# A change to a kernel

A Trainium2 kernel in Tile. Each change is traced through the code before it is run; then its result is given, and at the end why.

## The inputs

From the reference program:

~~~python
D_MODEL = 1024
BATCH = 1
SEQ = 256
DEPTH = 1
ATTN_HEADS = 8
HEAD_DIM = D_MODEL // 16
ATTN_WIDTH = ATTN_HEADS * HEAD_DIM
ROPE_DIM = HEAD_DIM // 4
ROPE_THETA = 500000.0
MOBA_BLOCK = 256
MOBA_TOP_K = 3
QUERY_CHUNK = 64
POOL_WINDOWS = (2, 4, 8, 16)
POOL_GROUPS = len(POOL_WINDOWS)
POOL_WIDTH = D_MODEL // 2
POOL_GROUP_DIM = POOL_WIDTH // POOL_GROUPS
N_BRANCHES = 2
IN_WIDTH = 3 * ATTN_WIDTH + POOL_WIDTH + N_BRANCHES * D_MODEL
D_FF = 2816
CONV_WIDTH = 3
EPS = 1e-6
NEG_INF = -1e30
kernel_name = "hybrid_moba_pool_convffn"
_drawn_inputs = setup_inputs
def setup_inputs(seed: int = 0) -> dict:
    key = jax.random.key(seed)
    ks = jax.random.split(key, 17)
    L = DEPTH
    f32 = jnp.float32
    def nrm(k, shape, scale):
        return jax.random.normal(k, shape, f32) * scale
    return {
        "x": nrm(ks[0], (BATCH, SEQ, D_MODEL), 1.0),
        "norm_mix_g": 1.0 + nrm(ks[1], (L, D_MODEL), 0.02),
        "w_in": nrm(ks[2], (L, D_MODEL, IN_WIDTH), D_MODEL ** -0.5),
        "b_gate": nrm(ks[3], (L, N_BRANCHES * D_MODEL), 0.1),
        "q_norm_g": 1.0 + nrm(ks[4], (L, HEAD_DIM), 0.02),
        "k_norm_g": 1.0 + nrm(ks[5], (L, HEAD_DIM), 0.02),
        "w_pool": nrm(ks[6], (L, POOL_GROUPS, POOL_GROUP_DIM, POOL_GROUP_DIM), POOL_GROUP_DIM ** -0.5),
        "pool_scale": 1.0 + nrm(ks[7], (L, POOL_WIDTH), 0.1),
        "w_branch_attn": nrm(ks[8], (L, ATTN_WIDTH, D_MODEL), ATTN_WIDTH ** -0.5),
        "w_branch_pool": nrm(ks[9], (L, POOL_WIDTH, D_MODEL), POOL_WIDTH ** -0.5),
        "w_out": nrm(ks[10], (L, D_MODEL, D_MODEL), D_MODEL ** -0.5),
        "norm_ffn_g": 1.0 + nrm(ks[11], (L, D_MODEL), 0.02),
        "w_up": nrm(ks[12], (L, D_MODEL, 2 * D_FF), D_MODEL ** -0.5),
        "conv_w": nrm(ks[13], (L, CONV_WIDTH, 2 * D_FF), CONV_WIDTH ** -0.5),
        "conv_b": nrm(ks[14], (L, 2 * D_FF), 0.02),
        "w_down": nrm(ks[15], (L, D_FF, D_MODEL), D_FF ** -0.5),
    }
def setup_inputs(seed=0):
    import zlib
    import numpy as np
    out = dict(_drawn_inputs(seed))
    spreads = {}
    factors = {'norm_mix_g': 4.839,
     'b_gate': 3.091,
     'q_norm_g': 8.0,
     'k_norm_g': 8.0,
     'norm_ffn_g': 4.003,
     'conv_b': 4.211}
    for name, (base, spread) in spreads.items():
        noise = np.random.default_rng([zlib.crc32(name.encode()), seed]).standard_normal(out[name].shape)
        drawn = base * np.exp(spread * noise) if base else spread * noise
        out[name] = __import__('jax').numpy.asarray(drawn.astype(out[name].dtype))
    for name, factor in factors.items():
        out[name] = (out[name] * factor).astype(out[name].dtype)
    return out
~~~

## The kernel

This version passes the check below.

~~~python
from contextlib import ExitStack
import concourse.bass as bass
import concourse.tile as tile
from concourse import mybir
from concourse.masks import make_identity
from concourse._compat import with_exitstack
F32 = mybir.dt.float32
F32R = mybir.dt.float32r
AF = mybir.ActivationFunctionType
ALU = mybir.AluOpType
AX = mybir.AxisListType
P = 128
S = 256
NT = S // P
D = 1024
KD = D // P
H = 8
DH = 64
AW = H * DH
KA = AW // P
PW = 512
NG = 4
WINDOWS = (2, 4, 8, 16)
FF = 2816
KF = FF // P
ROPE = 16
HALF = ROPE // 2
EPS = 1e-6
NEG = -1e30
CH = 2048
C_FFN = 0
C_BG = C_FFN + KD
C_PS = C_BG + 2 * KD
C_CW = C_PS + NG
C_CB = C_CW + 3 * 2 * KF
C_QG = C_CB + 2 * KF
C_KG = C_QG + DH
C_COS = C_KG + DH
C_SIN = C_COS + NT * ROPE
C_END = C_SIN + NT * ROPE
LAG = 3
WARM = 10
AHEAD = 5
@with_exitstack
def hybrid_layer_kernel(ctx: ExitStack, tc: tile.TileContext, xT_d, gmix_d, par_d, wqkv_d, wpg_d,
                        wpool_d, wba_d, wbp_d, wout_d, wup_d, wdn_d, out_d):
    nc = tc.nc
    const = ctx.enter_context(tc.tile_pool(name="const", bufs=1))
    raw_p = ctx.enter_context(tc.tile_pool(name="raw", bufs=4))
    whi_p = ctx.enter_context(tc.tile_pool(name="whi", bufs=4))
    wlo_p = ctx.enter_context(tc.tile_pool(name="wlo", bufs=4))
    act = ctx.enter_context(tc.tile_pool(name="act", bufs=1))
    mm = ctx.enter_context(tc.tile_pool(name="mm", bufs=4, space=bass.MemoryType.PSUM))
    ps2 = ctx.enter_context(tc.tile_pool(name="ps2", bufs=2, space=bass.MemoryType.PSUM))
    mixer = ExitStack()
    tmp = mixer.enter_context(tc.tile_pool(name="tmp", bufs=2))
    def bank(name):
        return mm.tile([P, 512], F32, tag="mm", name=name)
    def high(hi, src, scale=1.0):
        nc.scalar.activation(hi, src, AF.Copy, scale=scale)
    def low(lo, hi, src, scale=None):
        if scale is None:
            nc.vector.tensor_tensor(lo, src, hi.bitcast(F32), ALU.subtract)
        else:
            nc.vector.scalar_tensor_tensor(lo, src, scale, hi.bitcast(F32), ALU.mult, ALU.subtract)
    def mm3(out, st, mv, start, stop, **kw):
        (sh, sl), (mh, ml) = st, mv
        nc.tensor.matmul(out, sh, mh, start=start, stop=False, **kw)
        nc.tensor.matmul(out, sh, ml, start=False, stop=False, **kw)
        nc.tensor.matmul(out, sl, mh, start=False, stop=stop, **kw)
    order = [("q", wqkv_d[c]) for c in range(2)] + [("k", wqkv_d[2 + c]) for c in range(2)]
    order += [("v", wqkv_d[4 + c]) for c in range(2)] + [("p", wpg_d[c]) for c in range(2)]
    order += [("g", wpg_d[2 + c]) for c in range(6)] + [("pool", wpool_d)]
    order += [("g", wpg_d[2 + c]) for c in range(6, KD)]
    order += [("bp", wbp_d[c]) for c in range(2)] + [("ba", wba_d[c]) for c in range(2)]
    order += [("o", wout_d[c]) for c in range(4)]
    for i in range(KF):
        order.append(("up", wup_d[i]))
        if i >= LAG and (i - LAG) % 2 == 0:
            order.append(("dn", wdn_d[(i - LAG) // 2]))
    order += [("dn", wdn_d[c]) for c in range((KF - LAG + 1) // 2, KF // 2)]
    raws, his, los = {}, {}, {}
    loaded = [0]
    def load(parts=1, between=None):
        c = loaded[0]
        if c == len(order):
            return
        loaded[0] += 1
        name, src = order[c]
        n = src.shape[-1]
        raws[c] = raw_p.tile([P, CH], F32, tag="raw", name=f"raw_{name}{c}")
        cuts = [i * n // parts for i in range(parts + 1)] if isinstance(parts, int) else parts
        for i in range(len(cuts) - 1):
            if between:
                between(i)
            nc.sync.dma_start(out=raws[c][:, cuts[i]:cuts[i + 1]], in_=src[:, cuts[i]:cuts[i + 1]])
    pieces = []
    for c, (name, src) in enumerate(order):
        n, parts = src.shape[-1], 4 if name == "q" else 2 if src.shape[-1] == CH else 1
        pieces += [(c, slice(i * n // parts, (i + 1) * n // parts), i == 0, i == parts - 1) for i in range(parts)]
    at = [0, 0]
    def next_high():
        if at[0] < len(pieces):
            c, sl, first, _ = pieces[at[0]]
            at[0] += 1
            if first:
                his[c] = whi_p.tile([P, CH], F32R, tag="whi", name=f"hi_{order[c][0]}{c}")
                los[c] = wlo_p.tile([P, CH], F32R, tag="wlo", name=f"lo_{order[c][0]}{c}")
            high(his[c][:, sl], raws[c][:, sl])
    def next_low():
        if at[1] < at[0]:
            c, sl, _, last = pieces[at[1]]
            at[1] += 1
            low(los[c][:, sl], his[c][:, sl], raws[c][:, sl])
            if last:
                load()
    used = [0]
    def ahead(upto=0):
        next_high()
        next_low()
        if at[1] - sum(p[0] < used[0] for p in pieces) < upto:
            next_high()
            next_low()
    def chunk(name):
        c = used[0]
        used[0] += 1
        assert order[c][0] == name and all(p[0] > c for p in pieces[at[1]:]), (name, order[c][0])
        print("lead", name, c, [p[0] for p in pieces[:at[1]]].count(c+1), at[1]-len([p for p in pieces if p[0]<c]))
        return his[c], los[c]
    ones = const.tile([P, P], F32, name="ones")
    nc.vector.memset(ones, 1.0)
    gmix = const.tile([P, KD], F32, name="gmix")
    nc.scalar.dma_start(out=gmix, in_=gmix_d)
    xT = act.tile([P, KD, S], F32, name="xT")
    xhi = act.tile([P, KD, S], F32R, tag="xhi", name="xhi")
    xlo = act.tile([P, KD, S], F32R, tag="xlo", name="xlo")
    par = const.tile([P, C_END], F32, name="par")
    scrap = const.tile([P, 1], F32, name="scrap")
    nc.scalar.activation(scrap, ones[:, 0:1], AF.Copy)
    XC = ([0, 512, 1024, 2048], [0, 1024, 2048])
    for c in range(2):
        def with_x(i):
            sl = slice(4 * c + XC[c][i] // 512, 4 * c + XC[c][i + 1] // 512)
            nc.sync.dma_start(out=xT[:, sl, :], in_=xT_d[:, sl, :])
        load(XC[c], with_x)
    load(2)
    nc.sync.dma_start(out=par, in_=par_d)
    load()
    warm = bank("ps_warm")
    for i in range(WARM):
        nc.tensor.matmul(warm[:, 0:P], ones, ones, start=True, stop=True)
    ident = const.tile([P, P], F32, name="ident")
    make_identity(nc, ident)
    mhalf = const.tile([P, H], F32, name="mhalf")
    nc.gpsimd.memset(mhalf, -0.5)
    mask = const.tile([P, 3, P], F32, name="mask")
    nc.gpsimd.memset(mask, 0.0)
    nc.gpsimd.affine_select(out=mask[:, 1:3, :], in_=mask[:, 1:3, :], compare_op=ALU.is_ge, fill=NEG,
                            base=0, pattern=[[0, 2], [-1, P]], channel_multiplier=1)
    rcnt = const.tile([P, 16], F32, name="rcnt")
    nc.gpsimd.iota(rcnt, pattern=[[1, 16]], base=1, channel_multiplier=0,
                   allow_small_or_imprecise_dtypes=True)
    ssum = tmp.tile([P, S], F32, tag="ssum", bufs=1, name="ssum")
    for k in range(KD):
        if k == 0:
            nc.vector.tensor_scalar(xhi[:, k, :], xT[:, k, :], gmix[:, k:k + 1], None, op0=ALU.mult)
        else:
            high(xhi[:, k, :], xT[:, k, :], gmix[:, k:k + 1])
        low(xlo[:, k, :], xhi[:, k, :], xT[:, k, :], gmix[:, k:k + 1])
        ahead()
        if k == 0:
            nc.gpsimd.tensor_tensor(ssum, xT[:, 0, :], xT[:, 0, :], ALU.mult)
        else:
            s1 = tmp.tile([P, S], F32, tag="pl", name=f"s1_{k}")
            nc.gpsimd.tensor_tensor(s1, xT[:, k, :], xT[:, k, :], ALU.mult)
            nc.gpsimd.tensor_tensor(ssum, ssum, s1, ALU.add)
    nc.vector.reciprocal(rcnt, rcnt)
    R1 = const.tile([P, S], F32, name="R1")
    rtok1 = const.tile([P, NT], F32, name="rtok1")
    R2 = const.tile([P, S], F32, name="R2")
    rtok2 = const.tile([P, NT], F32, name="rtok2")
    diag = const.tile([P, NT, P], F32, name="diag")
    def token_rms(pr, ss, rtok, name):
        for t in range(NT):
            nc.tensor.matmul(pr[:, t:t + 1], ss[:, t * P:(t + 1) * P], ones[:, 0:1], start=True, stop=True)
        v = const.tile([P, NT], F32, name=f"var_{name}")
        nc.vector.tensor_scalar(v, pr[:, 0:NT], 1.0 / D, EPS, op0=ALU.mult, op1=ALU.add)
        nc.gpsimd.tensor_tensor(rtok, v, mhalf[:, 0:NT], ALU.pow)
    def diagonal(rtok):
        for t in range(NT):
            nc.vector.tensor_scalar(diag[:, t, :], ident, rtok[:, t:t + 1], None, op0=ALU.mult)
    def spread_rms(pb, R):
        nc.tensor.matmul(pb, ones, diag.rearrange("p t c -> p (t c)"), start=True, stop=True)
        nc.vector.tensor_copy(R, pb)
    qkT = act.tile([P, 2, KA, S], F32, tag="qk", name="qkT")
    qT, kT = qkT[:, 0], qkT[:, 1]
    vn = act.tile([P, 2 * NT, AW], F32, tag="v", name="vn")
    def project(name, hook):
        pt = [bank(f"ps_{name}{t}") for t in range(NT)]
        for k in range(KD):
            if k % 4 == 0:
                hi, lo = chunk(name)
            sl = slice((k % 4) * 512, (k % 4 + 1) * 512)
            for sx, wx in ((xhi, hi), (xlo, hi), (xhi, lo)):
                for t in range(NT):
                    nc.tensor.matmul(pt[t], sx[:, k, t * P:(t + 1) * P], wx[:, sl], start=k == 0 and sx is xhi and wx is hi,
                                     stop=k == KD - 1 and wx is lo)
            hook(k)
        return pt
    def norm_evacuate(pt, t, gcol, name):
        r = rtok1[:, t:t + 1]
        g = par[:, None, gcol:gcol + DH].to_broadcast([P, H, DH])
        p3 = pt.rearrange("p (h d) -> p h d", d=DH)
        qg = tmp.tile([P, 2, 3 * P], F32, tag="big", bufs=4, name=f"qg_{name}{t}")
        qg = qg.rearrange("p a b -> p (a b)")[:, 0:AW].rearrange("p (h d) -> p h d", d=DH)
        q2 = tmp.tile([P, H, DH], F32, tag="q2", bufs=1, name=f"q2_{name}{t}")
        nc.scalar.activation(q2, p3, AF.Square, scale=r)
        nc.vector.scalar_tensor_tensor(qg, p3, r, g, ALU.mult, ALU.mult)
        ss = tmp.tile([P, H], F32, tag="ss", name=f"ss_{name}{t}")
        nc.vector.tensor_reduce(ss, q2, axis=AX.X, op=ALU.add)
        nc.vector.tensor_scalar(ss, ss, 1.0 / DH, EPS, op0=ALU.mult, op1=ALU.add)
        rh = tmp.tile([P, H], F32, tag="rh", name=f"rh_{name}{t}")
        nc.gpsimd.tensor_tensor(rh, ss, mhalf[:, 0:H], ALU.pow)
        nc.gpsimd.tensor_tensor(qg, qg, rh[:, :, None].to_broadcast([P, H, DH]), ALU.mult)
        cos = par[:, None, C_COS + t * ROPE:C_COS + (t + 1) * ROPE].to_broadcast([P, H, ROPE])
        sin = par[:, None, C_SIN + t * ROPE:C_SIN + (t + 1) * ROPE]
        ta = tmp.tile([P, H, ROPE], F32, tag="ropea", name=f"ra_{name}{t}")
        tb = tmp.tile([P, H, ROPE], F32, tag="ropeb", name=f"rb_{name}{t}")
        nc.gpsimd.tensor_tensor(ta, qg[:, :, 0:ROPE], cos, ALU.mult)
        nc.gpsimd.tensor_tensor(tb[:, :, 0:HALF], qg[:, :, HALF:ROPE],
                                sin[:, :, 0:HALF].to_broadcast([P, H, HALF]), ALU.mult)
        nc.gpsimd.tensor_tensor(tb[:, :, HALF:ROPE], qg[:, :, 0:HALF],
                                sin[:, :, HALF:ROPE].to_broadcast([P, H, HALF]), ALU.mult)
        nc.gpsimd.tensor_tensor(qg[:, :, 0:ROPE], ta, tb, ALU.add)
        return qg
    def to_heads(qg, t, dst, name):
        pq = bank(f"ps_t{name}{t}")
        flat = qg.rearrange("p h d -> p (h d)")
        for j in range(KA):
            nc.tensor.transpose(pq[:, j * P:(j + 1) * P], flat[:, j * P:(j + 1) * P], ident)
        nc.scalar.activation(dst[:, :, t * P:(t + 1) * P], pq.rearrange("p (j c) -> p j c", c=P), AF.Copy)
    def on_q(k):
        if k % 2 == 1:
            next_high()
            if k > 1:
                next_low()
    def on_k(k):
        if k == 0:
            stat.append(ps2.tile([P, 2, 512], F32, tag="ps2", name="ps_n1"))
            token_rms(stat[0][:, 0, :], ssum, rtok1, "n1")
        if k % 2 == 1:
            ahead()
        if k == 1:
            diagonal(rtok1)
            qg.append(norm_evacuate(ptq[0], 0, C_QG, "q"))
        if k == 3:
            qg.append(norm_evacuate(ptq[1], 1, C_QG, "q"))
        if k == 5:
            spread_rms(stat[0][:, 1, 0:S], R1)
    def on_v(k):
        if k % 2 == 1:
            ahead()
        if k == 1:
            kg.append(norm_evacuate(ptk[0], 0, C_KG, "k"))
        if k == 3:
            kg.append(norm_evacuate(ptk[1], 1, C_KG, "k"))
    qg, kg, stat = [], [], []
    ptq = project("q", on_q)
    ptk = project("k", on_k)
    ptv = project("v", on_v)
    for t in range(NT):
        nc.scalar.activation(vn[:, t, :], ptv[t], AF.Copy, scale=rtok1[:, t:t + 1])
    for t in range(NT):
        to_heads(qg[t], t, qT, "q")
    due = {}
    clock = [0]
    def later(n, fn, *args):
        due.setdefault(clock[0] + n, []).append((fn, args))
    def tick():
        clock[0] += 1
        for fn, args in due.pop(clock[0], []):
            fn(*args)
    def feature_tile(w, c, name):
        hi, lo = w
        ps = bank(f"ps_{name}")
        for k in range(KD):
            sl = slice(k * 256 + c * P, k * 256 + (c + 1) * P)
            mm3(ps[:, 0:S], (hi[:, sl], lo[:, sl]), (xhi[:, k, :], xlo[:, k, :]), k == 0, k == KD - 1)
        return ps
    poolh = act.tile([P, NG, S], F32R, tag="poolh", name="poolh")
    pooll = act.tile([P, NG, S], F32R, tag="pooll", name="pooll")
    PAD = 16
    def pool_group(g, ps):
        w = WINDOWS[g]
        u = tmp.tile([P, PAD + S], F32, tag="pu", name=f"pu{g}")
        nc.gpsimd.memset(u[:, 0:PAD], 0.0)
        nc.vector.tensor_tensor(u[:, PAD:], ps[:, 0:S], R1, ALU.mult)
        cur, step = u, 1
        while step < w:
            nxt = tmp.tile([P, PAD + S], F32, tag=f"pw{step % 3}", bufs=2, name=f"pw{g}_{step}")
            nc.gpsimd.tensor_copy(nxt[:, 0:step], cur[:, 0:step])
            nc.gpsimd.tensor_tensor(nxt[:, step:], cur[:, step:], cur[:, 0:PAD + S - step], ALU.add)
            cur, step = nxt, 2 * step
        later(2, pool_mean, g, u, cur)
    def pool_mean(g, u, cur):
        w = WINDOWS[g]
        pl = tmp.tile([P, S], F32, tag="pl", name=f"pl{g}")
        nc.vector.scalar_tensor_tensor(pl, cur[:, PAD:], 1.0 / w, u[:, PAD:], ALU.mult, ALU.subtract)
        fix = tmp.tile([P, 16], F32, tag="fix", name=f"fix{g}")
        nc.vector.tensor_tensor(fix[:, 0:w - 1], cur[:, PAD:PAD + w - 1], rcnt[:, 0:w - 1], ALU.mult)
        nc.vector.tensor_tensor(pl[:, 0:w - 1], fix[:, 0:w - 1], u[:, PAD:PAD + w - 1], ALU.subtract)
        high(poolh[:, g, :], pl)
        later(1, low, pooll[:, g, :], poolh[:, g, :], pl)
    for b in range(2):
        w = chunk("p")
        for c in range(2):
            ps = feature_tile(w, c, f"u{b}{c}")
            tick()
            ahead()
            pool_group(2 * b + c, ps)
        if b == 0:
            for t in range(NT):
                to_heads(kg[t], t, kT, "k")
    ath = act.tile([P, KA, S], F32R, tag="ath", name="ath")
    atl = act.tile([P, KA, S], F32R, tag="atl", name="atl")
    gates = act.tile([P, 2 * KD, S], F32, name="gates")
    def scores(hp):
        ps = ps2.tile([P, 2, 512], F32, tag="ps2", name=f"ps_s{hp}")
        for j in range(2):
            rows = slice(j * DH, (j + 1) * DH)
            nc.tensor.matmul(ps[:, j, 0:S], qT[rows, hp, P:S], kT[rows, hp, :], start=True, stop=True)
            nc.tensor.matmul(ps[:, j, S:S + P], qT[rows, hp, 0:P], kT[rows, hp, 0:P], start=True, stop=True)
        sm = tmp.tile([P, 2, 3 * P], F32, tag="big", bufs=4, name=f"sm{hp}")
        nc.vector.tensor_tensor(sm, ps[:, :, 0:3 * P],
                                mask.rearrange("p a b -> p (a b)")[:, None, :].to_broadcast([P, 2, 3 * P]), ALU.add)
        mx = tmp.tile([P, 2, 2], F32, tag="mx", name=f"mx{hp}")
        nc.vector.tensor_reduce(mx[:, 1, :], sm[:, :, 0:S], axis=AX.X, op=ALU.max)
        nc.vector.tensor_reduce(mx[:, 0, :], sm[:, :, S:3 * P], axis=AX.X, op=ALU.max)
        nc.vector.tensor_scalar(mx, mx, -(DH ** -0.5), None, op0=ALU.mult)
        sums = tmp.tile([P, 2, 2], F32, tag="sums", name=f"sums{hp}")
        for j in range(2):
            for t, cols in ((1, slice(0, S)), (0, slice(S, 3 * P))):
                nc.scalar.activation(sm[:, j, cols], sm[:, j, cols], AF.Exp, bias=mx[:, t, j:j + 1],
                                     scale=DH ** -0.5, accum_out=sums[:, t, j:j + 1])
        later(3, weigh, hp, sm, sums)
    def weigh(hp, sm, sums):
        pp = ps2.tile([P, 2, 512], F32, tag="ps2", name=f"ps_p{hp}")
        for j in range(2):
            for b in range(3):
                nc.tensor.transpose(pp[:, j, b * P:(b + 1) * P], sm[:, j, b * P:(b + 1) * P], ident)
        rs = tmp.tile([P, 2, 2], F32, tag="rs", name=f"rs{hp}")
        nc.vector.reciprocal(rs, sums)
        pT = tmp.tile([P, 2, 3 * P], F32, tag="big", bufs=4, name=f"pT{hp}")
        nc.scalar.activation(pT, pp[:, :, 0:3 * P], AF.Copy)
        later(1, values, hp, pT, rs)
    def values(hp, pT, rs):
        po = bank(f"ps_o{hp}")
        pov = po[:, 0:2 * P].rearrange("p (t j d) -> p t j d", t=2, j=2)
        for j in range(2):
            h = 2 * hp + j
            cs = slice(h * DH, (h + 1) * DH)
            nc.tensor.matmul(pov[:, 0, j, :], pT[:, j, S:3 * P], vn[:, 0, cs], start=True, stop=True)
            nc.tensor.matmul(pov[:, 1, j, :], pT[:, j, 0:P], vn[:, 0, cs], start=True, stop=False)
            nc.tensor.matmul(pov[:, 1, j, :], pT[:, j, P:S], vn[:, 1, cs], start=False, stop=True)
        an = tmp.tile([P, 2, 2, DH], F32, tag="an", name=f"an{hp}")
        nc.vector.tensor_tensor(an, pov, rs[:, :, :, None].to_broadcast([P, 2, 2, DH]), ALU.mult)
        later(1, heads_out, hp, an)
    def heads_out(hp, an):
        pa = bank(f"ps_a{hp}")
        for t in range(NT):
            nc.tensor.transpose(pa[:, t * P:(t + 1) * P], an[:, t].rearrange("p j d -> p (j d)"), ident)
        high(ath[:, hp, :], pa[:, 0:S])
        low(atl[:, hp, :], ath[:, hp, :], pa[:, 0:S])
    def sigmoids(*fs):
        for f in fs:
            nc.scalar.activation(gates[:, f, :], gates[:, f, :], AF.Sigmoid, bias=par[:, C_BG + f:C_BG + f + 1])
    def pool_maps():
        wph, wpl = chunk("pool")
        for i in range(2):
            pm = bank(f"ps_m{i}")
            for g in (2 * i, 2 * i + 1):
                sl = slice(g * P, (g + 1) * P)
                mm3(pm[:, (g % 2) * S:(g % 2 + 1) * S], (wph[:, sl], wpl[:, sl]),
                    (poolh[:, g, :], pooll[:, g, :]), True, True)
            later(1 + i, pool_scaled, i, pm)
    def pool_scaled(i, pm):
        for g in (2 * i, 2 * i + 1):
            o = pm[:, (g % 2) * S:(g % 2 + 1) * S]
            high(poolh[:, g, :], o, par[:, C_PS + g:C_PS + g + 1])
        for g in (2 * i, 2 * i + 1):
            o = pm[:, (g % 2) * S:(g % 2 + 1) * S]
            low(pooll[:, g, :], poolh[:, g, :], o, par[:, C_PS + g:C_PS + g + 1])
    for n in range(2 * KD):
        if n % 4 == 0:
            scores(n // 4)
        if n == 12:
            pool_maps()
            ahead()
        b, c = n // 2, n % 2
        if c == 0:
            w = chunk("g")
        ps = feature_tile(w, c, f"g{n}")
        tick()
        ahead(AHEAD if n % 2 else 0)
        nc.vector.tensor_tensor(gates[:, n, :], ps[:, 0:S], R1, ALU.mult)
        if n == 2 * KD - 2:
            sigmoids(*range(KD, n + 1))
    sigmoids(2 * KD - 1)
    def branch(src, oph, opl, j, w):
        hi, lo = w
        ps = bank(f"ps_b{src}{j}")
        for k in range(4):
            sl = slice(k * 512 + (j % 4) * P, k * 512 + (j % 4 + 1) * P)
            mm3(ps[:, 0:S], (hi[:, sl], lo[:, sl]), (oph[:, k, :], opl[:, k, :]), k == 0, k == 3)
        return ps
    for j in range(KD):
        if j % 4 == 0:
            w = chunk("bp")
        ps = branch("p", poolh, pooll, j, w)
        if j % 2 == 1:
            tick()
            ahead()
        if j in (4, 6):
            ahead()
        sigmoids(j)
        nc.vector.tensor_tensor(gates[:, KD + j, :], ps[:, 0:S], gates[:, KD + j, :], ALU.mult)
    mixer.close()
    tmp = ctx.enter_context(tc.tile_pool(name="ffn", bufs=2))
    mh = act.tile([P, KD, S], F32R, tag="qk", name="mh")
    ml = act.tile([P, KD, S], F32R, tag="v", name="ml")
    pend = []
    for j in range(KD):
        if j % 4 == 0:
            w = chunk("ba")
        ps = branch("a", ath, atl, j, w)
        if j in (1, 3):
            ahead()
        nc.vector.tensor_tensor(gates[:, j, :], ps[:, 0:S], gates[:, j, :], ALU.mult)
        nc.gpsimd.tensor_tensor(gates[:, j, :], gates[:, j, :], gates[:, KD + j, :], ALU.add)
        high(mh[:, j, :], gates[:, j, :])
        if j:
            low(ml[:, j - 1, :], mh[:, j - 1, :], gates[:, j - 1, :])
    low(ml[:, KD - 1, :], mh[:, KD - 1, :], gates[:, KD - 1, :])
    hhi = act.tile([P, KD, S], F32R, tag="xhi", name="hhi")
    hlo = act.tile([P, KD, S], F32R, tag="xlo", name="hlo")
    ss2 = tmp.tile([P, S], F32, tag="ss2", bufs=1, name="ss2")
    def tile_part(w, opers, c, ps, ks):
        hi, lo = w
        oph, opl = opers
        for k in ks:
            sl = slice(k * 256 + c * P, k * 256 + (c + 1) * P)
            mm3(ps[:, 0:S], (hi[:, sl], lo[:, sl]), (oph[:, k, :], opl[:, k, :]), k == 0, k == KD - 1)
    def residual(j, ps):
        nc.vector.tensor_tensor(xT[:, j, :], ps[:, 0:S], xT[:, j, :], ALU.add)
        high(hhi[:, j, :], xT[:, j, :], par[:, C_FFN + j:C_FFN + j + 1])
        s2 = tmp.tile([P, S], F32, tag="s2", name=f"s2_{j}")
        nc.scalar.activation(s2, xT[:, j, :], AF.Square)
        if j == 0:
            nc.gpsimd.tensor_copy(ss2, s2)
        else:
            nc.gpsimd.tensor_tensor(ss2, ss2, s2, ALU.add)
        low(hlo[:, j, :], hhi[:, j, :], xT[:, j, :], par[:, C_FFN + j:C_FFN + j + 1])
    for b in range(4):
        w = chunk("o")
        ps = [bank(f"ps_out{b}{c}") for c in range(2)]
        if b == 0:
            for ks in (range(KD - 1), range(KD - 1, KD)):
                for c in range(2):
                    tile_part(w, (mh, ml), c, ps[c], ks)
            ahead()
            residual(0, ps[0])
            ahead()
            residual(1, ps[1])
        else:
            for c in range(2):
                tile_part(w, (mh, ml), c, ps[c], range(KD))
                ahead()
                residual(2 * b + c, ps[c])
    acch, accl = {}, {}
    def taps(u, f, c):
        cw = [par[:, C_CW + j * 2 * KF + f:C_CW + j * 2 * KF + f + 1] for j in range(3)]
        nc.vector.scalar_tensor_tensor(c[:, 1:S], u[:, 0:S - 1], cw[1], c[:, 1:S], ALU.mult, ALU.add)
        nc.vector.scalar_tensor_tensor(c[:, 2:S], u[:, 0:S - 2], cw[0], c[:, 2:S], ALU.mult, ALU.add)
    def normed(ps, f, name):
        u = tmp.tile([P, S], F32, tag="u", bufs=4, name=f"u_{name}")
        nc.vector.tensor_tensor(u, ps[:, 0:S], R2, ALU.mult)
        c = tmp.tile([P, S], F32, tag="cv", bufs=5, name=f"c_{name}")
        cw = par[:, C_CW + 2 * 2 * KF + f:C_CW + 2 * 2 * KF + f + 1]
        nc.scalar.activation(c, u, AF.Identity, scale=cw, bias=par[:, C_CB + f:C_CB + f + 1])
        return u, c
    def gate_done(i, uc):
        taps(uc[0], i, uc[1])
        nc.scalar.activation(uc[1], uc[1], AF.Silu)
    def value_done(i, g, uc):
        taps(uc[0], KF + i, uc[1])
        nc.vector.tensor_tensor(uc[1], g[1], uc[1], ALU.mult)
        acch[i] = tmp.tile([P, S], F32R, tag="ah", bufs=LAG + 2, name=f"ah{i}")
        accl[i] = tmp.tile([P, S], F32R, tag="al", bufs=LAG + 2, name=f"al{i}")
        high(acch[i], uc[1])
        return uc[1]
    acc = []
    wd = {}
    def down(i, ms):
        if i % 2 == 0 and i // 2 not in wd:
            wd[i // 2] = chunk("dn")
        hi, lo = wd[i // 2]
        for m in ms:
            sl = slice((i % 2) * D + m * P, (i % 2) * D + (m + 1) * P)
            o = acc[m // 4][:, (m // 2) % 2, (m % 2) * S:(m % 2 + 1) * S]
            first = i == 0 and m % 2 == 0
            nc.tensor.matmul(o, hi[:, sl], acch[i], start=first, stop=False, skip_group_check=True)
            nc.tensor.matmul(o, hi[:, sl], accl[i], start=False, stop=False, skip_group_check=True)
            nc.tensor.matmul(o, lo[:, sl], acch[i], start=False, stop=i == KF - 1, skip_group_check=True)
    def finish(i, act_i):
        low(accl[i], acch[i], act_i)
    def up_tile(w, c, i):
        ps = bank(f"ps_up{i}_{c}")
        tile_part(w, (hhi, hlo), c, ps, range(KD))
        return ps
    w0 = chunk("up")
    ps0 = [bank(f"ps_up0_{c}") for c in range(2)]
    for ks in (range(KD - 1), range(KD - 1, KD)):
        for c in range(2):
            tile_part(w0, (hhi, hlo), c, ps0[c], ks)
    stat = ps2.tile([P, 2, 512], F32, tag="ps2", name="ps_n2")
    token_rms(stat[:, 0, :], ss2, rtok2, "n2")
    ahead()
    w = chunk("up")
    ps = [bank("ps_up1_0")]
    tile_part(w, (hhi, hlo), 0, ps[0], range(4))
    diagonal(rtok2)
    spread_rms(stat[:, 1, 0:S], R2)
    tile_part(w, (hhi, hlo), 0, ps[0], range(4, KD))
    ug = normed(ps0[0], 0, "g0")
    uv = normed(ps0[1], KF, "v0")
    gate_done(0, ug)
    done = value_done(0, ug, uv)
    for i in range(1, KF):
        if i > 1:
            w = chunk("up")
            ps = [up_tile(w, 0, i)]
        ug = normed(ps[0], i, f"g{i}")
        if i > 1:
            ahead()
        finish(i - 1, done)
        ps.append(up_tile(w, 1, i))
        uv = normed(ps[1], KF + i, f"v{i}")
        gate_done(i, ug)
        ahead()
        if i >= LAG:
            if i == LAG:
                acc += [ps2.tile([P, 2, 512], F32, tag="ps2", name=f"ps_d{n}") for n in range(2)]
            down(i - LAG, range(KD))
            ahead(AHEAD)
        done = value_done(i, ug, uv)
    finish(KF - 1, done)
    for i in range(KF - LAG, KF - 2):
        down(i, range(KD))
        ahead()
        ahead()
    for b in (0, 2, 1, 3):
        for i in (KF - 2, KF - 1):
            down(i, (2 * b, 2 * b + 1))
        o = tmp.tile([P, 2, S], F32, tag="o", bufs=2, name=f"o{b}")
        nc.vector.tensor_tensor(o, acc[b // 2][:, b % 2, :].rearrange("p (a s) -> p a s", a=2),
                                xT[:, 2 * b:2 * b + 2, :], ALU.add)
        nc.sync.dma_start(out=out_d[:, 2 * b:2 * b + 2, :], in_=o)
    last = {}
    for i in nc.cur_bb.bb.instructions:
        if i.engine in last:
            tc.add_manual_dep(i, last[i.engine].name,
                              mybir.DependencyInfo(mybir.DependencyClass.NoSync, mybir.DependencyReason.DATA),
                              reason="program order")
        last[i.engine] = i
def _tiles(np, w, cols):
    k, n = w.shape
    return w.reshape(k // P, P, n // cols, cols).transpose(2, 1, 0, 3)
def _layout(np, x, norm_mix_g, w_in, b_gate, q_norm_g, k_norm_g, w_pool, pool_scale, w_branch_attn,
            w_branch_pool, w_out, norm_ffn_g, w_up, conv_w, conv_b, w_down):
    def cols(v):
        return v.reshape(-1, P).T
    def every(v):
        return np.broadcast_to(v.reshape(1, -1), (P, v.size))
    w_in = w_in[0]
    wqkv = _tiles(np, w_in[:, :3 * AW], 512).reshape(3, P, 2, CH).transpose(0, 2, 1, 3).reshape(6, P, CH)
    wpg = _tiles(np, w_in[:, 3 * AW:], 256).reshape(-1, P, CH)
    up = w_up[0].reshape(D, 2, KF, P).transpose(0, 2, 1, 3).reshape(D, 2 * FF)
    f = np.float32
    inv = np.power(f(500000.0), -(np.arange(HALF, dtype=f) / f(HALF))).astype(f)
    ang = np.arange(S, dtype=f)[:, None] * inv[None, :]
    cos, sin = np.cos(ang).astype(f), np.sin(ang).astype(f)
    cc = np.concatenate([cos, cos], 1).reshape(NT, P, ROPE).transpose(1, 0, 2).reshape(P, -1)
    ss = np.concatenate([-sin, sin], 1).reshape(NT, P, ROPE).transpose(1, 0, 2).reshape(P, -1)
    par = np.concatenate([cols(norm_ffn_g[0]), cols(b_gate[0]), cols(pool_scale[0]),
                          cols(conv_w[0]), cols(conv_b[0]),
                          every(q_norm_g[0]), every(k_norm_g[0]), cc, ss], axis=1)
    return {
        "xT": x[0].T.reshape(KD, P, S).transpose(1, 0, 2),
        "gmix": cols(norm_mix_g[0]),
        "par": par,
        "wqkv": wqkv,
        "wpg": wpg,
        "wpool": w_pool[0].transpose(1, 0, 2).reshape(P, NG * P),
        "wba": _tiles(np, w_branch_attn[0], 512).reshape(2, P, CH),
        "wbp": _tiles(np, w_branch_pool[0], 512).reshape(2, P, CH),
        "wout": _tiles(np, w_out[0], 256).reshape(4, P, CH),
        "wup": _tiles(np, up, 256).reshape(KF, P, CH),
        "wdn": w_down[0].reshape(KF // 2, 2, P, D).transpose(0, 2, 1, 3).reshape(KF // 2, P, CH),
    }
def kernel(**inputs):
    import numpy as np
    import concourse.bacc as bacc
    from concourse.bass_utils import run_bass_kernel_spmd
    nc = bacc.Bacc("TRN2", target_bir_lowering=False, num_devices=1)
    arrays, args = {}, []
    for name, a in _layout(np, **{k: np.asarray(v) for k, v in inputs.items()}).items():
        a = np.ascontiguousarray(a)
        arrays[f"in_{name}"] = a
        args.append(nc.dram_tensor(f"in_{name}", a.shape, mybir.dt.from_np(a.dtype), kind="ExternalInput").ap())
    args.append(nc.dram_tensor("out_T", (P, KD, S), F32, kind="ExternalOutput").ap())
    with tile.TileContext(nc) as tc:
        hybrid_layer_kernel(tc, *args)
    r = run_bass_kernel_spmd(nc, [arrays], core_ids=[0])
    got = r.results[0]["out_T"]
    return np.ascontiguousarray(got.transpose(2, 1, 0).reshape(1, S, D))
~~~

## The check

Each version is built for the chip and then run in the instruction-level simulator with its race detector on. The run must end, and the outputs must be finite and agree with the reference within bounds. A version can fail by a data race, a semaphore race, a deadlock, NaN or inf, wrong values, a read of memory that it has not written, or a refusal by the build. The simulator fills memory that was never written with NaN and refuses most reads of bytes that still belong to an earlier tile. Tile gives a tile its slot at its first write; tiles of one tag take their slots in the order in which the code first writes them, while other ready work may be reordered; a deadlock over slots is found when the kernel is built.

## Change 1, to the kernel above

~~~diff
--- before.py
+++ after.py
@@ -70,8 +70,8 @@
         nc.tensor.matmul(out, sl, mh, start=False, stop=stop, **kw)
     order = [("q", wqkv_d[c]) for c in range(2)] + [("k", wqkv_d[2 + c]) for c in range(2)]
     order += [("v", wqkv_d[4 + c]) for c in range(2)] + [("p", wpg_d[c]) for c in range(2)]
-    order += [("g", wpg_d[2 + c]) for c in range(6)] + [("pool", wpool_d)]
-    order += [("g", wpg_d[2 + c]) for c in range(6, KD)]
+    order += [("g", wpg_d[2 + c]) for c in range(5)] + [("pool", wpool_d)]
+    order += [("g", wpg_d[2 + c]) for c in range(5, KD)]
     order += [("bp", wbp_d[c]) for c in range(2)] + [("ba", wba_d[c]) for c in range(2)]
     order += [("o", wout_d[c]) for c in range(4)]
     for i in range(KF):
@@ -376,24 +376,24 @@
             nc.scalar.activation(gates[:, f, :], gates[:, f, :], AF.Sigmoid, bias=par[:, C_BG + f:C_BG + f + 1])
     def pool_maps():
         wph, wpl = chunk("pool")
+        pm = ps2.tile([P, 2, 512], F32, tag="ps2", name="ps_m")
+        for g in range(NG):
+            sl = slice(g * P, (g + 1) * P)
+            mm3(pm[:, g // 2, (g % 2) * S:(g % 2 + 1) * S], (wph[:, sl], wpl[:, sl]),
+                (poolh[:, g, :], pooll[:, g, :]), True, True)
         for i in range(2):
-            pm = bank(f"ps_m{i}")
-            for g in (2 * i, 2 * i + 1):
-                sl = slice(g * P, (g + 1) * P)
-                mm3(pm[:, (g % 2) * S:(g % 2 + 1) * S], (wph[:, sl], wpl[:, sl]),
-                    (poolh[:, g, :], pooll[:, g, :]), True, True)
-            later(1 + i, pool_scaled, i, pm)
-    def pool_scaled(i, pm):
-        for g in (2 * i, 2 * i + 1):
-            o = pm[:, (g % 2) * S:(g % 2 + 1) * S]
+            later(1 + i, pool_scaled, pm, (2 * i, 2 * i + 1))
+    def pool_scaled(pm, gs):
+        for g in gs:
+            o = pm[:, g // 2, (g % 2) * S:(g % 2 + 1) * S]
             high(poolh[:, g, :], o, par[:, C_PS + g:C_PS + g + 1])
-        for g in (2 * i, 2 * i + 1):
-            o = pm[:, (g % 2) * S:(g % 2 + 1) * S]
+        for g in gs:
+            o = pm[:, g // 2, (g % 2) * S:(g % 2 + 1) * S]
             low(pooll[:, g, :], poolh[:, g, :], o, par[:, C_PS + g:C_PS + g + 1])
     for n in range(2 * KD):
         if n % 4 == 0:
             scores(n // 4)
-        if n == 12:
+        if n == 10:
             pool_maps()
             ahead()
         b, c = n // 2, n % 2
@@ -474,7 +474,7 @@
         else:
             for c in range(2):
                 tile_part(w, (mh, ml), c, ps[c], range(KD))
-                ahead()
+                ahead(7)
                 residual(2 * b + c, ps[c])
     acch, accl = {}, {}
     def taps(u, f, c):
@@ -527,10 +527,10 @@
     ahead()
     w = chunk("up")
     ps = [bank("ps_up1_0")]
-    tile_part(w, (hhi, hlo), 0, ps[0], range(4))
+    tile_part(w, (hhi, hlo), 0, ps[0], range(6))
     diagonal(rtok2)
     spread_rms(stat[:, 1, 0:S], R2)
-    tile_part(w, (hhi, hlo), 0, ps[0], range(4, KD))
+    tile_part(w, (hhi, hlo), 0, ps[0], range(6, KD))
     ug = normed(ps0[0], 0, "g0")
     uv = normed(ps0[1], KF, "v0")
     gate_done(0, ug)
~~~

### Trace

1. The diff, in order.
 - `order`: "pool" moves from index 14 to 13, after five "g" chunks.
 - `pool_maps`: two `mm` banks become one `ps2` tile [P,2,512], two banks. `pool_scaled` reads `pm[:, g // 2, ...]`.
 - `pool_maps()` moves from n == 12 to n == 10.
 - Output projection, b = 1..3: `ahead()` becomes `ahead(7)`, touching tags `raw`, `whi`, `wlo`.
 - Up chunk 1: the split of k moves from 4 to 6.

2. Chunk order. The indices are q 0-1, k 2-3, v 4-5, p 6-7, g 8-12, pool 13, g 14-16, bp 17-18, ba 19-20, o 21-24, up0..up3 25-28, dn0 29, up4 30, up5 31, dn1 32, up6 33. The g chunks are fetched at even n, so n = 0..8 takes 8..12. At n = 10 `chunk("pool")` takes 13 and `chunk("g")` takes 14. The name half of the assert holds.

3. Is each chunk lowered before `chunk` asserts it? Pieces end at 30 for g12, 31 for pool, 33, 35 and 37 for g14..16. The x loop leaves `at[1]` = 8, q 11, k 15, v 19, p 23. In the gates, n=0 gives 24 and n=1 gives 26 (25-22=3 < 5, so an extra). n=2 gives 27, n=3 gives 29, n=4 30, n=5 31, and one per step up to 35 at n=9. At n=10 pool needs 31 and 35 stand. `ahead()` gives 36, g14 needs 33, and the tile's ahead gives 37. n=11 gives 38, n=12 needs 35, n=14 needs 37 with 40 present. The loop ends at 42, bp17 needs 39. The assert holds throughout.

4. Does a `whi` slot wait come too early near the pool chunk? Piece index 35 (chunk 16) is written at n=10 and takes the slot of chunk 12, last read at n=9. Chunk 17 (index 37) replaces chunk 13, whose readers are the pool matmuls at the start of n=10. Index 37 comes at n=11. Each wait points backwards.

5. `ps2` has two slots of two banks; with four `mm` banks that is 8, unchanged. The first writes run: ps_s2 at n=8, ps_m at the start of n=10, ps_p2 in the tick of n=10 (`later(3)` from n=8), ps_s3 at n=12, ps_p3 at n=14. ps_m needs ps_p1 gone: its reader is the `pT` copy at n=6. ps_p2 needs ps_s2 gone: its reader is the mask add at n=8. ps_s3 can take the slot of ps_p2, read at n=10, or of ps_m, whose last readers run in the ticks of n=10 and n=11 (`later(1)`, `later(2)`). Nothing here waits on a later instruction.

6. Banks and flags. `pm[:, g // 2, (g % 2) * S:...]` is 256 fp32 wide, so g 0,1 fill the first bank and g 2,3 the second; no output crosses a bank. Each group starts with `start=True`. The Trainium skill (PSUM) says that clears the bits of the whole bank and not the data. The neighbour group is already finished, so its sums stay. The scalar and vector reads of one bank are ordered by the framework's bank tracking.

7. Who writes `poolh` and `pooll` before n=10? Group 3 queues `pool_mean` at clock 4, firing at clock 6 (n=1), with its low at n=2. All four groups are written. All twelve pool matmuls are emitted before `pool_scaled` overwrites `poolh`, and that overwrite is a tracked dependency. The branch reads at bp j=0 come after the tick of n=11. The operands `wph[:, sl]` stay within the 512 columns of the pool chunk's single piece.

8. The lead with `ahead(7)`. From 42, the bp aheads (j=1,3,4,5,6,7) give 48, ba gives 50, and o b=0 gives 52.
 - b=1: the sum of used pieces is 49; c=0 gives 53 then 54, c=1 gives 55 then 56. Index 55 is chunk 26, slot of 22; the c=1 matmuls of chunk 22 are emitted just before.
 - b=2: the sum is 51; c=0 gives 57 then, as 6 < 7, 58. Index 57 is chunk 27, slot of chunk 23. Chunk 23 is still to be read by `tile_part` for c=1.
 - b=3: the sum is 53; c=0 gives 60. Index 59 is chunk 28, slot of 24, again with c=1 to come. c=1 gives 61.

9. Is that a cycle? The manual dependencies keep each engine in program order, so the scalar engine sits at `high` of chunk 27 until the matmuls for c=1 of b=2 finish. Those matmuls need `mh`/`ml` (written in the ba loop), chunk 23's hi/lo (already lowered), and bank ps_out21. With four `mm` slots that bank needs ps_out01 gone, read by `residual(1)` in b=0. None of it lies behind the stalled `high`. The vector engine's `low` and `residual(4)` also wait, but the tensor engine does not need them for c=1. For b=3, ps_out31 needs ps_out11, read in `residual(3)`; same result. These are stalls without a cycle.

10. Later slots with the larger lead. After up0, `ahead` gives 62: index 61 is chunk 29, slot of 25, whose two halves are already emitted. i=1 gives 63, i=2 gives 65 (chunk 30, slot of 26, finished at i=1), i=3 gives 66, 67, 68 (chunk 32, slot of 28, finished). At i=4 the second ahead reaches index 69, chunk 33, while `down(1)` is still to come. `down(1)` needs `acch[1]`, `accl[1]` from `finish(1)` at i=2 and `acc`, taken at i=3, so it runs without that `high`. At i=5 the count reaches 74. The old code's lead (58 at the end of o) also reaches 74 there, so later trips match it. At i=6 both take chunk 36 before `down(3)` reads dn1, and there too `down(3)` has its operands from `finish(3)` at i=4.

11. Raw tiles: `load()` follows the last low of chunk c and fetches chunk c+4, so its slot's readers are always emitted earlier, whatever the lead. `next_high` therefore finds `raws[c]` present: chunk 28 was loaded when 24 was lowered.

12. The split 6/8 of up1_0: k = 0..5, then `spread_rms` into `stat[:, 1, 0:S]`, then k = 6, 7. The open group is in its own `mm` bank, so the start flag of `spread_rms` cannot clear its bits. `diagonal(rtok2)` and R2 are still written before `normed` reads R2. Start at k=0 and stop at k=7 remain.

13. The riskiest access is the `high` of chunk 27 at b=2, c=0, waiting on chunk 23's remaining reader. It closes because `tile_part(w, (mh, ml), c, ps[c], range(KD))` for c=1 depends only on earlier work. The sums themselves keep their terms. The forecast is a pass, with residual doubt on the scheduler's handling of that forward slot wait.

Verdict before the run: it passes the check (chance of passing: 90 in 100).

### Result

The version deadlocked.

~~~text
DeadlockException: Deadlock detected!
Tile hi_dn29_1955 (needed by I-1957, InstActivation from kernel.py::60) is waiting for a slot of tag 'whi' of pool 'whi' (bufs=4); all of that tag's slots are held by hi_up25_1769, hi_up26_1807, hi_up27_1847, hi_up28_1885.
Tile raw_up33_2112 (needed by I-2113, InstDMACopy from kernel.py::96) is waiting for a slot of tag 'raw' of pool 'raw' (bufs=4); all of that tag's slots are held by raw_dn29_1811, raw_dn32_1959, raw_up30_1851, raw_up31_1889.
If the tiles on a line above must be live at the same time, raise bufs= for their tag or give some of them another tag.
  line 621, in kernel: with tile.TileContext(nc) as tc:
~~~

## Trying a fix

`hi_dn29` waits on `whi` slots held by `up25` to `up28`; this is piece 61. `on_q` issues its first `next_high` without a `next_low`, so `at[0]` stays one above `at[1]`. `ahead(7)` ends the output projection at `at[1]` = 61 and `at[0]` = 62. The high of piece 61 therefore precedes `residual(7)` on the scalar engine. It needs chunk 25's slot, whose up0 matmuls at k=7 need `hhi[:, 7, :]` from that later `residual(7)`: a cycle. `raw_up33` waits behind it, because `raw_dn29` cannot be read. Pieces 0 to 60 may be high by then, so the repair must end at `at[1]` = 60 or less. A threshold of 6 does this and keeps a raised lead; dropping the argument would undo the line.

~~~diff
--- before.py
+++ after.py
@@ -475,5 +475,5 @@
             for c in range(2):
                 tile_part(w, (mh, ml), c, ps[c], range(KD))
-                ahead(7)
+                ahead(6)
                 residual(2 * b + c, ps[c])
     acch, accl = {}, {}
~~~

With 6, `at[1]` runs 54, 55, 57, 58, 59, 60; piece 61 becomes high only after both up0 tiles are emitted. Pieces 57 and 59 still wait on later matmuls, but those need only earlier results. At i=4, piece 69 is taken before `down(1)`, whose operands exist from i=2. At i=5 the count reaches 74, as in the passing kernel. The remaining risk is a second fault in the moved pool maps that the build stop hid. Chance of passing: 92 in 100.

The patched version passed the check.

The run confirms that `ahead(6)` cures the deadlock and that the moved pool maps pass the check; the patched version was not run on a chip. The cause's "the repair must end at `at[1]` = 60 or less" holds only with the call before `residual`. Placing `ahead(7)` after `residual(2 * b + c, ps[c])` is another place to mend, untried. The patch gives up at most one piece of the lead.

## Why change 1 failed

A slot wait is safe only if the readers that free the slot need nothing emitted later on the stalled engine. The closing loop of `add_manual_dep` fixes that order. Before the change, plain `ahead()` left the counters (`at[0]`, `at[1]`) at 59, 58 when the output projection ended, so no piece of dn29 was taken before the up matmuls.

On a chip. The build stops while the instructions are being ordered, so no program exists and nothing reaches a chip.

The trace in hindsight. Step 8 went wrong. It counted lows and read them as highs: "c=1 gives 61". Step 10 repeats this: "After up0, `ahead` gives 62: index 61 is chunk 29, slot of 25, whose two halves are already emitted". That high is emitted before `chunk("up")`. The same offset makes its piece 69 (chunk 33) a high of the first `ahead` at i=4, not the second, which is harmless; the patched version takes it there too and passed. Lines that show the offset are `if k > 1: next_low()` in `on_q` and the order of the two calls in `ahead`.

Step 8 also dates piece 59 (chunk 28) to b = 3; in the failing version it is taken at b = 2, c = 1, before either half of chunk 24 is emitted. Step 9's reason still covers it, because those readers need only `mh`, `ml`, lowered weights and banks freed earlier. Step 9 did not ask the same of chunk 25, whose readers need `hhi`, written on the stalled engine. Step 4 places pieces 35 and 37 one trip late (n = 9 and n = 10 are right), harmlessly. Step 13 picked the chunk 27 wait as riskiest and missed this one.

To carry over. When a change raises a prefetch lead in a kernel that forces program order per engine, count the counter that takes slots (`at[0]` here). For each slot whose readers are not yet emitted, check whether those readers need, directly or through another engine, anything that the stalled engine does later, be it a write or a read that frees a slot.
